# A change to a kernel

A Trainium2 kernel in Tile. Each change is traced through the code before it is run; then its result is given, and at the end why.

## The inputs

From the reference program:

~~~python
D_MODEL = 1024
BATCH = 1
SEQ = 256
DEPTH = 2
N_MIXERS = 4
HEAD_DIM = 64
N_HEADS = D_MODEL // HEAD_DIM
ROT_DIM = HEAD_DIM // 4
ROPE_THETA = 500000.0
Q_BLOCK = 128
DIL_CONFIGS = ((128, 1), (512, 4), (2048, 16))
N_HEADS_DIL = 8
DIL_GROUP_WIDTH = N_HEADS_DIL * HEAD_DIM
DIL_IN_WIDTH = len(DIL_CONFIGS) * 3 * DIL_GROUP_WIDTH
IDX_HEADS = 8
IDX_DIM = 64
TOPK_TOKENS = 256
DSA_IN_WIDTH = 3 * D_MODEL + IDX_HEADS * IDX_DIM + IDX_DIM + IDX_HEADS
MOBA_BLOCK = 256
MOBA_TOPK = 3
MOBA_Q_CHUNK = 32
D_FF = 4 * D_MODEL
PLE_DIM = 256
EPS = 1e-6
GRID_W = 64
CTX_LEN = 256
ROPE_THETA_2 = 10000.0
N_MOD = 6
MLA_HEADS = 8
MLA_NOPE = 64
MLA_ROPE = 32
MLA_V = 64
MLA_Q_RANK = 384
MLA_KV_RANK = 256
POOL_WINDOWS = (2, 4, 8, 16)
POOL_WIDTH = 512
POOL_GROUP = POOL_WIDTH // len(POOL_WINDOWS)
MIX0_IN = MLA_Q_RANK + MLA_KV_RANK + MLA_ROPE + POOL_WIDTH
MIX0_OUT = MLA_HEADS * MLA_V + POOL_WIDTH
GQA_HEADS = 8
GQA_KV_HEADS = 2
GQA_HEAD_DIM = 128
D_FF_2 = 2816
CONV_W = 3
def setup_inputs(seed=0):
    out = dict(first_inputs(seed))
    for name, value in second_inputs(seed + 1).items():
        if name != "x":
            out[name + "_2"] = value
    return out
def setup_inputs(seed=0):
    import zlib
    import numpy as np
    out = dict(_drawn_inputs(seed))
    spreads = {}
    factors = {'g_ple': 7.303,
     'ctx_2': 2.94,
     'b_mod_2': 2.848,
     'mla_g_q_2': 8.0,
     'mla_g_kv_2': 8.0,
     'pool_scale_2': 6.97,
     'gqa_g_q_2': 8.0,
     'gqa_g_k_2': 8.0,
     'ffn_conv_b_2': 8.0}
    for name, (base, spread) in spreads.items():
        noise = np.random.default_rng([zlib.crc32(name.encode()), seed]).standard_normal(out[name].shape)
        drawn = base * np.exp(spread * noise) if base else spread * noise
        out[name] = __import__('jax').numpy.asarray(drawn.astype(out[name].dtype))
    for name, factor in factors.items():
        out[name] = (out[name] * factor).astype(out[name].dtype)
    return out
~~~

## The kernel

This version passes the check below. Parts that the changes do not touch are left out, as marked.

~~~python
from contextlib import ExitStack
import numpy as np
import concourse.bass as bass
import concourse.tile as tile
from concourse import mybir
from concourse._compat import with_exitstack
F32 = mybir.dt.float32
F32R = mybir.dt.float32r
BF16 = mybir.dt.bfloat16
I32 = mybir.dt.int32
AF = mybir.ActivationFunctionType
ALU = mybir.AluOpType
# ... lines 13 to 16 left out
T = 256
# ... lines 18 to 20 left out
NCH = FF2 // 128
EPS = 1e-6
NEG = -1.0e30
# ... lines 24 to 31 stand in the diff
def shape_constants():
    p = np.arange(128)
    c = np.zeros((128, C_END), np.float32)
    c[:, C_ID:C_ID + 128] = np.eye(128)
    c[:, C_NU:C_NU + 128] = np.where(p[:, None] >= p[None, :], -1.0, 0.0)
    c[:, C_NO:C_NO + 128] = -1.0
    q = np.arange(T)
    c[:, C_SB:C_SB + 256] = np.where(p[:, None] < q[None, :], 0.0, NEG)
    c[:, C_SB + 256:C_SB + 384] = np.where(p[:, None] < p[None, :], 0.0, NEG)
    for g, (window, dil) in enumerate(DIL):
        for qt, off, n in ((0, C_D0, 128), (1, C_D1, 256)):
# ... lines 43 to 45 left out
    c[:, C_IF:C_IF + 8] = np.float32(500000.0) ** (-np.arange(0, 16, 2, dtype=np.float32) / np.float32(16))
    def axial(rope_dim):
        n = rope_dim // 4
        t = np.arange(T)
# ... lines 50 to 53 left out
    ca, sa = axial(32)
# ... lines 55 to 57 left out
    c[:, C_A:C_A + 32] = pack(ca)
# ... lines 59 to 63 left out
    t = np.arange(T)
    pool = np.zeros((4, T, T), np.float32)
    for g, w in enumerate(POOL_WINDOWS):
        lo = np.clip(t - w // 2, 0, T)
        hi = np.clip(t - w // 2 + w, 0, T)
        s = np.arange(T)[:, None]
        m = ((s >= lo[None, :]) & (s < hi[None, :])) / (hi - lo)[None, :].astype(np.float64)
        pool[g] = m - np.eye(T)
    return {"const_a": c, "const_pool": pool}
def pi_parts(m):
# ... lines 74 to 76 left out
    for _ in range(2):
# ... lines 78 to 80 left out
        parts.append(float(v))
        rest -= v
    parts.append(float(np.float32(rest)))
    return float(np.float32(1.0 / two_pi)), parts
@with_exitstack
def two_block_kernel(ctx: ExitStack, tc: tile.TileContext, a: dict, out: bass.AP, dbg=None):
    nc = tc.nc
    dbg = dbg or {}
    act, vec, gp, pe = nc.scalar, nc.vector, nc.gpsimd, nc.tensor
    const = ctx.enter_context(tc.tile_pool(name="const", bufs=1))
    wsp = ctx.enter_context(tc.tile_pool(name="wsp", bufs=4))
    whp = ctx.enter_context(tc.tile_pool(name="whp", bufs=3))
    mainp = ctx.enter_context(tc.tile_pool(name="mainp", bufs=8))
    tmpp = ctx.enter_context(tc.tile_pool(name="tmpp", bufs=2))
    rowp = ctx.enter_context(tc.tile_pool(name="rowp", bufs=3))
    smallp = ctx.enter_context(tc.tile_pool(name="smallp", bufs=8))
    fillp = ctx.enter_context(tc.tile_pool(name="fillp", bufs=1))
    dramp = ctx.enter_context(tc.tile_pool(name="dramp", bufs=1, space=DRAM))
    accp = ctx.enter_context(tc.tile_pool(name="accp", bufs=2, space=PSUM))
    mmp = ctx.enter_context(tc.tile_pool(name="mmp", bufs=2, space=PSUM))
    fxp = ctx.enter_context(tc.tile_pool(name="fxp", bufs=2, space=PSUM))
    def acc2():
        return accp.tile([128, 1024], F32, tag="acc", name="acc")
    def mm1():
        return mmp.tile([128, 512], F32, tag="mm", name="mm")
    def fx1():
        return fxp.tile([128, 512], F32, tag="fx", name="fx")
# ... lines 108 to 114 left out
    ident = const.tile([128, 128], F32, name="ident")
    ident_b = const.tile([128, 128], BF16, name="ident_b")
    nu = const.tile([128, 128], F32R, name="nu")
    no = const.tile([128, 128], F32R, name="no")
    sbm = const.tile([128, 384], BF16, name="sbm")
    dm0 = const.tile([128, 384], BF16, name="dm0")
    dm1 = const.tile([128, 768], BF16, name="dm1")
    misc = const.tile([128, C_END - C_IF], F32, name="misc")
# ... lines 123 to 136 left out
    def stage():
        return wsp.tile([128, 1024], F32, tag="ws", name="ws")
    def wload(parts, n):
        st = stage()
# ... lines 141 to 148 left out
        h = whp.tile([128, 1024], F32R, tag="wh", name="wh")
        l = whp.tile([128, 1024], F32R, tag="wl", name="wl")
        act.copy(out=h[:, 0:n], in_=st[:, 0:n])
        vec.tensor_sub(out=l[:, 0:n], in0=st[:, 0:n], in1=f32(h[:, 0:n]))
# ... lines 153 to 163 left out
        act.copy(out=h, in_=src)
        vec.tensor_sub(out=l, in0=src, in1=f32(h))
    def row(src):
        t = rowp.tile([128, 1024], F32, tag="row", name="row")
        n = src.shape[-1]
        nc.sync.dma_start(out=t[:, 0:n], in_=src.partition_broadcast(128))
        return t[:, 0:n]
    def tmp(shape=(128, 1024)):
        n = int(np.prod(shape[1:]))
        return tmpp.tile([128, 1024], F32, tag="t4", name="t4")[:, 0:n]
    def rstd_of(ss, n, w):
        v = small(w)
        vec.tensor_scalar(out=v, in0=ss, scalar1=1.0 / n, scalar2=EPS, op0=ALU.mult, op1=ALU.add)
# ... lines 177 to 184 left out
    def flip_group(src, grp, tt, bank):
        th, tl = grp
        cn = th.shape[1]
# ... lines 188 to 192 left out
    def to_T(src, f, tt, bank):
        c0 = 0
        for grp in f.groups:
# ... lines 196 to 198 left out
    def norm_one(src, g, shift, f, tt, bank):
# ... lines 200 to 203 left out
        c0 = 0
        for grp in f.groups:
# ... lines 206 to 214 left out
    class Feat:
        def __init__(self, alloc, n, name, paired=False):
            self.H, self.L, self.groups = [], [], []
            per = 2 if paired else 4
            for c0 in range(0, n, per):
                cn = min(per, n - c0)
# ... lines 221 to 227 left out
                for c in range(cn):
                    self.H.append(th[:, c, :])
                    self.L.append(tl[:, c, :])
# ... lines 231 to 234 left out
    def c4(shape, dt, name):
        return fillp.tile(shape, dt, tag="c4", name=name, bufs=12)
    def tok_blocks(y, us, blocks, first, last):
        for tt in range(2):
# ... lines 239 to 244 left out
    def lin_tok(u, n, w, order=None, y=None):
# ... lines 246 to 248 left out
        while i < n:
# ... lines 250 to 255 left out
    queues = {"ctx": [], "mod": [], "main": []}
    credit = {"ctx": 0.0, "mod": 0.0, "main": 0.0}
# ... lines 258 to 263 stand in the diff
            open_banks[q] = w < 0
            credit[q] -= abs(w)
        except StopIteration:
            open_banks[q] = False
            queues[q].pop(0)
            if q == "mod":
                credit[q] = 0.0
    def clean(q):
        while open_banks[q]:
            fill_step(q)
    def fill(n, q="ctx"):
        if q in rival:
            clean(rival[q])
        credit[q] += n
        while credit[q] > 0 and queues[q]:
            fill_step(q)
        if not queues[q]:
            credit[q] = 0.0
    def drain(g, q="ctx"):
        while g in queues[q]:
            fill(1 - credit[q], q)
    def drain_main():
# ... lines 286 to 310 stand in the diff
        nc.sync.dma_start(out=cr[8:16, :], in_=a["c_ctx_2"].rearrange("(k p) -> k p", p=128))
        ps = fx1()
        pe.transpose(ps[:, 0:16], cr[0:16, :], ident[0:16, 0:16])
# ... lines 314 to 325 stand in the diff
        vec.tensor_copy(out=pf, in_=pi)
        ang = small(16)
        for tt in range(2):
            vec.tensor_scalar(out=ang[:, tt * 8:tt * 8 + 8], in0=misc_at(C_IF, 8), scalar1=pf[:, tt:tt + 1],
                              scalar2=None, op0=ALU.mult)
        magic = 12582912.0
        for m in (1024.0, 1.0):
            inv, parts = pi_parts(m)
            k = small(16)
            vec.tensor_scalar(out=k, in0=ang, scalar1=inv, scalar2=None, op0=ALU.mult)
            vec.tensor_scalar(out=k, in0=k, scalar1=magic, scalar2=None, op0=ALU.add)
            vec.tensor_scalar(out=k, in0=k, scalar1=-magic, scalar2=None, op0=ALU.add)
            for c in parts:
                nxt = small(16)
                vec.scalar_tensor_tensor(out=nxt, in0=k, scalar=-c, in1=ang, op0=ALU.mult, op1=ALU.add)
                ang = nxt
        lim = 3.1415925
        vec.tensor_scalar(out=ang, in0=ang, scalar1=lim, scalar2=-lim, op0=ALU.min, op1=ALU.max)
        ab = small(16)
# ... lines 345 to 350 stand in the diff
            nc.sync.dma_start(out=cr[66:88, :], in_=a["ffn_conv_b_2"][i].rearrange("(c p) -> c p", p=128))
            ps = fx1()
            pe.transpose(ps[:, 0:88], cr[0:88, :], ident[0:88, 0:88])
            vec.tensor_copy(out=cvw[i], in_=ps[:, 0:88])
        cr = tmp((128, 128))
        nc.sync.dma_start(out=cr[0:4, :], in_=a["pool_scale_2"].rearrange("b (c p) -> (b c) p", p=128))
        ps = fx1()
# ... lines 358 to 364 stand in the diff
        for grp in grps:
            bt = fillp.tile([128, 512], F32, tag="xd", name="gvb", bufs=2)
            gp.memset(bt, 0.0)
            src = a["b_mod_2"][i, grp * 2048:(grp + 1) * 2048].rearrange("(q n) -> q n", q=4)
            for q in range(4):
                nc.sync.dma_start(out=bt[32 * q:32 * q + 2, :], in_=src[q, :].partition_broadcast(2))
            ps = fx1()
            for kc in range(8):
                for hf in range(2):
                    st = stage()
                    c0 = grp * 2048 + hf * 1024
                    nc.sync.dma_start(out=st, in_=w[kc * 128:(kc + 1) * 128, c0:c0 + 1024])
                    for q2 in range(2):
                        q = hf * 2 + q2
                        pe.matmul(ps[32 * q:32 * q + 32, :], cst[:, kc, :], st[:, q2 * 512:(q2 + 1) * 512],
                                  start=kc == 0, stop=kc == 7)
                yield -1.0
            mt = tmp((128, 512))
            vec.scalar_tensor_tensor(out=mt, in0=ps, scalar=one_t[:, grp:grp + 1], in1=bt, op0=ALU.add, op1=ALU.add)
# ... lines 384 to 395 stand in the diff
        vec.tensor_add(out=h[:, tt, :], in0=h[:, tt, :], in1=t)
    def stick(u):
        w_in, w_out = a["w_in_sb"][0], a["w_out_sb"][0]
        with tc.tile_pool(name="sb", bufs=2) as p:
            o = Feat(m4, 8, "o", paired=True)
            qkv = {}
            def proj(g):
                qT = p.tile([128, 2, T], F32, tag="qT", name="qT")
                kT = p.tile([128, 2, T], F32, tag="kT", name="kT")
                v = p.tile([128, 2, 256], F32, tag="v", name="v")
                for part, dst in ((0, qT), (1, kT)):
                    blocks = [wblock(w_in, b * 4, 4, part * D + g * 256, 256) for b in range(2)]
                    ps = mm1()
                    for c in range(2):
                        for kc in range(8):
                            bh, bl = blocks[kc // 4]
                            s = slice(c * 128, (c + 1) * 128)
                            mm3(ps[:, c * 256:(c + 1) * 256], bh[:, kc % 4, s], bl[:, kc % 4, s],
                                u.H[kc], u.L[kc], kc == 0, kc == 7)
                        if c == 0:
                            yield -2.6
                    pv = ps.rearrange("p (c t) -> p c t", c=2)
                    if part == 0:
                        act.mul(out=dst, in_=pv, mul=0.125)
                    else:
                        vec.tensor_copy(out=dst, in_=pv)
                    yield 2.6
                blocks = [wblock(w_in, b * 4, 4, 2 * D + g * 256, 256) for b in range(2)]
                ps = mm1()
                for tt in range(2):
                    for kc in range(8):
                        bh, bl = blocks[kc // 4]
                        s = slice(tt * 128, (tt + 1) * 128)
                        mm3(ps[:, tt * 256:(tt + 1) * 256], u.H[kc][:, s], u.L[kc][:, s],
                            bh[:, kc % 4, :], bl[:, kc % 4, :], kc == 0, kc == 7)
                    if tt == 0:
                        yield -2.6
                act.copy(out=v, in_=ps.rearrange("p (t c) -> p t c", t=2))
                qkv[g] = (qT, kT, v)
                yield 2.6
            def attend(g):
                qT, kT, v = qkv.pop(g)
                zs, parts = [], []
                for j in range(2):
# ... lines 440 to 457 left out
                    vec.scalar_tensor_tensor(out=e, in0=zv, scalar=0.0, in1=e, op0=ALU.max, op1=ALU.add)
# ... lines 459 to 461 left out
                    parts.append((sh, sl))
                    if j == 0:
                        yield FILL["sb3"]
                yield FILL["sb1"]
                for j in range(2):
                    z = zs[j]
                    sh, sl = parts[j]
                    for hh in range(2):
                        for x in (sh, sl):
                            pe.matmul(z[:, hh, 128:256], no, x[:, hh, 256:384], start=False, stop=False,
                                      skip_group_check=True)
                            pe.matmul(z[:, hh, 0:384], nu, x[:, hh, :], start=False, stop=x is sl,
# ... lines 474 to 476 left out
                    yield FILL["sb2"]
                    ps = mm1()
# ... lines 479 to 483 left out
                                      start=kt == 0, stop=kt == 1)
                    o.put(2 * g + j, ps[:, 0:256])
# ... lines 486 to 491 stand in the diff
                for t in attend(g):
                    work(t)
                    if g < 3:
# ... lines 495 to 504 stand in the diff
            y = [acc2(), acc2()]
            hT = {}
            def up(g):
                blocks = [wblock(w1, b * 4, 4, g * 256, 256) for b in range(2)]
                ps = mm1()
                for c in range(2):
                    for kc in range(8):
                        bh, bl = blocks[kc // 4]
                        s = slice(c * 128, (c + 1) * 128)
                        mm3(ps[:, c * 256:(c + 1) * 256], bh[:, kc % 4, s], bl[:, kc % 4, s],
                            u.H[kc], u.L[kc], kc == 0, kc == 7)
                r = p.tile([128, 512], F32, tag="r", name="r")
                act.activation(out=r, in_=ps, func=AF.Relu)
                vec.tensor_mul(out=r, in0=r, in1=r)
                hh = p.tile([128, 2, T], F32R, tag="hh", name="hh")
                hl = p.tile([128, 2, T], F32R, tag="hl", name="hl")
                put_split(hh, hl, r.rearrange("p (c t) -> p c t", c=2))
                hT[g] = (hh, hl)
            def down(g):
                hh, hl = hT.pop(g)
                us = [(hh[:, c, :], hl[:, c, :]) for c in range(2)]
                if g == G - 1:
                    tok_blocks(y, us, [wblock(w2, 2 * g + c, 1, 0, 1024) for c in range(2)], False, True)
                else:
                    for c in range(2):
                        tok_blocks(y, us[c:c + 1], [wblock(w2, 2 * g + c, 1, 0, 1024)], g == 0 and c == 0, False)
            up(0)
            for g in range(G):
                if g + 1 < G:
# ... lines 534 to 545 stand in the diff
        for tt in range(2):
            t = tmp()
            act.activation(out=t, in_=y[tt], func=AF.Sigmoid)
            vec.tensor_mul(out=t, in0=t, in1=pw[:, tt, :])
            vec.tensor_add(out=h[:, tt, :], in0=h[:, tt, :], in1=t)
    def ple_in(i, p):
        pf = Feat(lambda s, d, n: p.tile(s, d, name=n), 2, "pf")
        for tt in range(2):
# ... lines 554 to 559 stand in the diff
            for tt in range(2):
                ps = mm1()
                for kc in range(2):
                    ts = slice(tt * 128, (tt + 1) * 128)
                    mm3(ps, pf.H[kc][:, ts], pf.L[kc][:, ts], bh[:, kc, :], bl[:, kc, :], kc == 0, kc == 1)
                act.copy(out=pw[:, tt, nh * 512:(nh + 1) * 512], in_=ps)
        return pw
    def softmax(ps, P, scale, hold=None):
        nm = small()
        vec.tensor_reduce(out=nm, in_=ps, axis=AX.X, op=ALU.max, negate=True)
        nb = small()
        vec.tensor_scalar(out=nb, in0=nm, scalar1=scale, scalar2=None, op0=ALU.mult)
# ... lines 572 to 574 left out
        vec.reciprocal(out=r, in_=s)
        vec.tensor_scalar(out=P, in0=P, scalar1=r, scalar2=None, op0=ALU.mult)
    def dilated(u):
        w_in, w_out = a["w_in_dil"][0], a["w_out_dil"][0]
        wv = w_in.rearrange("k (g r n) -> k g r n", g=3, r=3)
        with tc.tile_pool(name="dl", bufs=2) as p:
            o = Feat(m4, 4, "o", paired=True)
            keep = {}
            def proj(qr):
                v = p.tile([128, 2, 3, 128], F32, tag="v", name="v")
                qk = p.tile([128, 3, 512], F32, tag="qk", name="qk")
                for g in range(3):
                    ps = [mm1(), mm1()]
                    for kb in range(4):
                        parts = [(wv[(2 * kb + k) * 128:(2 * kb + k + 1) * 128, g, :, qr * 128:(qr + 1) * 128],
                                  (3, 128)) for k in range(2)]
                        bh, bl = wload(parts, 768)
                        for k in range(2):
                            kc = 2 * kb + k
                            for tt in range(2):
                                ts = slice(tt * 128, (tt + 1) * 128)
                                mm3(ps[tt][:, 0:384], u.H[kc][:, ts], u.L[kc][:, ts],
                                    bh[:, k * 384:(k + 1) * 384], bl[:, k * 384:(k + 1) * 384], kc == 0, kc == 7)
                        yield -1.95
                    tok = p.tile([128, 2, 4, 64], F32, tag="tok", name="tok")
                    for tt in range(2):
                        act.copy(out=tok[:, tt], in_=ps[tt][:, 0:256].rearrange("p (n d) -> p n d", n=4))
                        act.copy(out=v[:, tt, g, :], in_=ps[tt][:, 256:384])
                    c = rope_c.unsqueeze(2).to_broadcast([128, 2, 4, 8])
                    s = rope_s.unsqueeze(2).to_broadcast([128, 2, 4, 8])
                    x1, x2 = tok[:, :, :, 0:8], tok[:, :, :, 8:16]
                    r = [p.tile([128, 2, 4, 8], F32, tag=f"rp{k}", name="rp", bufs=1) for k in range(2)]
                    vec.tensor_tensor(out=r[0], in0=x2, in1=s, op=ALU.mult)
                    vec.tensor_tensor(out=r[1], in0=x1, in1=s, op=ALU.mult)
                    vec.tensor_tensor(out=x1, in0=x1, in1=c, op=ALU.mult)
                    vec.tensor_tensor(out=x2, in0=x2, in1=c, op=ALU.mult)
                    vec.tensor_tensor(out=x1, in0=x1, in1=r[0], op=ALU.subtract)
                    vec.tensor_tensor(out=x2, in0=x2, in1=r[1], op=ALU.add)
                    ps = mm1()
                    for part in range(2):
                        for tt in range(2):
                            c0 = part * 256 + tt * 128
                            pe.transpose(ps[:, c0:c0 + 128],
                                         tok[:, tt, 2 * part:2 * part + 2, :].rearrange("p n d -> p (n d)"), ident)
                    act.copy(out=qk[:, g, :], in_=ps)
                    yield 0.5
                keep[qr] = (v, qk)
            def attend(qr, bank):
# ... lines 623 to 654 left out
                for hh in range(2):
                    P = p.tile([128, 768], F32, tag="P", name="P")
                    softmax(scs[hh][:, 0:768], P, 0.125)
                    Ps.append(P)
                yield FILL["dl1"]
                for hh in range(2):
                    ps = bank()
                    for g in range(3):
                        pe.transpose(ps[:, g * 128:(g + 1) * 128], Ps[hh][:, g * 256:g * 256 + 128], ident)
                    vec.tensor_copy(out=PT0[hh][:, :, 128:256], in_=ps[:, 0:384].rearrange("p (g t) -> p g t", g=3))
                    ps = bank()
                    for g in range(3):
                        pe.transpose(ps[:, g * 128:(g + 1) * 128], Ps[hh][:, g * 256 + 128:g * 256 + 256], ident)
                    act.copy(out=PT1[:, hh], in_=ps[:, 0:384].rearrange("p (g t) -> p g t", g=3))
                    yield FILL["dl2"]
                ps = bank()
# ... lines 671 to 679 left out
                o.put(qr, ps[:, 0:256])
                yield FILL["dl3"]
            for _ in proj(0):
                pass
            clean("ctx")
# ... lines 685 to 694 stand in the diff
    mla_w = {n: a[n + "_2"][0] for n in ("mix0_w_in", "mla_w_uq", "mla_w_uk", "mla_w_uv", "mix0_w_out")}
    def acc_pair():
        t = acc2()
        return [t[:, 0:512], t[:, 512:1024]]
    def mm_pair():
        return [mm1(), mm1()]
    def fx_pair():
        return [fx1(), fx1()]
    def fx_half():
# ... lines 704 to 709 stand in the diff
            n = min(per, kn - k0)
            bh, bl = wblock(w, k0, n, c0, cn)
            for k in range(n):
                kc = k0 + k
                for tt in range(2):
# ... lines 715 to 720 stand in the diff
        xv = x.rearrange("p h (n two) -> p h n two", two=2)
        x0, x1 = xv[:, :, :, 0], xv[:, :, :, 1]
        cb = c.unsqueeze(1).to_broadcast([128, nh, npair])
        sb_ = s.unsqueeze(1).to_broadcast([128, nh, npair])
        t = [p.tile([128, nh, npair], F32, tag=f"rq{k}_{nh}", name="rq", bufs=1) for k in range(2)]
        vec.tensor_tensor(out=t[0], in0=x1, in1=sb_, op=ALU.mult)
        vec.tensor_tensor(out=t[1], in0=x0, in1=sb_, op=ALU.mult)
        vec.tensor_tensor(out=x0, in0=x0, in1=cb, op=ALU.mult)
        vec.tensor_tensor(out=x1, in0=x1, in1=cb, op=ALU.mult)
        vec.tensor_tensor(out=x0, in0=x0, in1=t[0], op=ALU.subtract)
        vec.tensor_tensor(out=x1, in0=x1, in1=t[1], op=ALU.add)
    def mla_gen(u, rope, p, alloc, bank, pair, score_pair, res, prev):
        def al(shape, name):
            return alloc(shape, F32, name)
        grow = al([128, 640], "grow")
# ... lines 736 to 739 left out
        ps = yield from lin_part(u, KC, mla_w["mix0_w_in"], 0, 384, pair)
        for tt in range(2):
            r = rstd(ps[tt][:, 0:384], 384)
            t = tmp((128, 384))
            vec.scalar_tensor_tensor(out=t, in0=ps[tt][:, 0:384], scalar=r, in1=gq, op0=ALU.mult, op1=ALU.mult)
            to_T(t, cq, tt, bank)
        yield 0.01
        ck = Feat(alloc, 2, "ck", paired=True)
        ktok = [al([128, 8, 96], "ktok") for _ in range(2)]
        kr = p.tile([128, 2, 32], F32, tag="kr", name="kr", bufs=1)
        ps = yield from lin_part(u, KC, mla_w["mix0_w_in"], 384, 288, pair)
        for tt in range(2):
# ... lines 752 to 762 left out
        for tt in range(2):
            act.copy(out=pt[:, tt, :], in_=ps[tt])
        yield 0.01
        def heads_T(srcs, dst, e):
            for hp in range(0, 4, 2):
                ps1 = bank()
# ... lines 769 to 777 left out
        qT = []
        for hf in range(2):
# ... lines 780 to 789 left out
        for tt in range(2):
# ... lines 791 to 794 left out
        for tt in range(2):
# ... lines 796 to 798 left out
        for hf in range(2):
# ... lines 800 to 803 left out
        cat = Feat(alloc, 8, "cat", paired=True)
        st = stage()
        pws = st[:, 0:512].rearrange("p (g c) -> p g c", g=4)
        nc.sync.dma_start(out=pws, in_=a["pool_w_2"][0].rearrange("g k c -> k g c"))
        for g2 in range(2):
            st = stage()
# ... lines 810 to 812 left out
            ps1 = bank()
# ... lines 814 to 839 left out
    def soft_heads(nh, nk, q, k, v, dv, scale, dst, p, al, bank, score_pair):
# ... lines 841 to 851 left out
        def flip(hd):
            PT = al([128, 2 * nk, T], "PT")
            for qt, P in enumerate(Ps.pop(hd)):
                ps1 = bank()
# ... lines 856 to 864 left out
        def values(hds):
            ps1 = bank()
# ... lines 867 to 892 left out
    def conv_chunk(i, f, ps, p, hh, hl):
# ... lines 894 to 896 left out
        act.activation(out=t, in_=g, func=AF.Identity, scale=cw[:, NCH + f:NCH + f + 1],
                       bias=cw[:, 3 * NCH + f:3 * NCH + f + 1])
        vec.scalar_tensor_tensor(out=t[:, 1:T], in0=g[:, 0:T - 1], scalar=cw[:, f:f + 1], in1=t[:, 1:T],
                                 op0=ALU.mult, op1=ALU.add)
        vec.scalar_tensor_tensor(out=t[:, 0:T - 1], in0=g[:, 1:T], scalar=cw[:, 2 * NCH + f:2 * NCH + f + 1],
                                 in1=t[:, 0:T - 1], op0=ALU.mult, op1=ALU.add)
        act.activation(out=t, in_=t, func=AF.Silu)
        vec.tensor_mul(out=t, in0=u, in1=t)
        put_split(hh, hl, t)
    def up_chunk(i, f, u, bank):
        w = a["ffn_w_up_2"][i].rearrange("k (r n) -> k r n", r=2)
        ps = bank()
        blocks = []
        for kb in range(2):
            parts = [(w[(4 * kb + k) * 128:(4 * kb + k + 1) * 128, :, f * 128:(f + 1) * 128], (2, 128))
                     for k in range(4)]
            blocks.append(wload(parts, 1024))
# ... lines 914 to 920 left out
    def ffn2(i, u):
        w2 = a["ffn_w_down_2"][i]
        with tc.tile_pool(name="f2", bufs=2) as p:
            y = [acc2(), acc2()]
# ... lines 925 to 932 stand in the diff
                tok_blocks(y, [hT.pop(f) for f in fs], [wblock(w2, f, 1, 0, 1024) for f in fs],
                           fs[0] == 0, fs[-1] == NCH - 1)
            up(0)
            for f in range(NCH):
                if f + 1 < NCH:
# ... lines 938 to 949 stand in the diff
    def xc_source(k):
        return a["ctx_2"][0] if k == 0 else xc_d[k - 1]
    def ctx_norm(k, i, m):
        g, sft = mod_row(i, 1, m + 1), mod_row(i, 1, m)
        u = Feat(c4, KC, "uc")
        for tt in range(2):
            t = c4([128, D], F32, "xc")
            nc.sync.dma_start(out=t, in_=xc_source(k)[tt * 128:(tt + 1) * 128, :])
            norm_one(t, g, sft, u, tt, fx1)
        return u
    def ctx_gen():
# ... lines 961 to 963 left out
        yield from mla_gen(u, False, fillp, c4, fx1, fx_pair, fx_half, res, None)
        ctxk.update(kT=res["kT"], v=res["v"])
        cat = res.pop("cat")
        stage_done["cat"] = True
        gate = c4([128, D], F32, "gate")
        nc.sync.dma_start(out=gate, in_=mod[0][1, 2 * D:3 * D].partition_broadcast(128))
        for nh in range(2):
            ps = yield from lin_part(cat, 8, mla_w["mix0_w_out"], nh * 512, 512, fx_pair)
            for tt in range(2):
                sl = slice(nh * 512, nh * 512 + 512)
                t = fillp.tile([128, 512], F32, tag="xd", name="xd", bufs=2)
# ... lines 975 to 980 left out
        yield 4.0
        f = [c4([128, D], F32, "fsum") for _ in range(2)]
# ... lines 983 to 988 stand in the diff
                yield -5.2
                conv_chunk(0, f0 + k, ps, fillp, hT.H[k], hT.L[k])
                yield 0.01
            for nh in range(2):
                ps = [fx1(), fx1()]
# ... lines 994 to 1001 left out
                for tt in range(2):
                    o = f[tt][:, nh * 512:(nh + 1) * 512]
                    if gi == 0:
                        vec.tensor_copy(out=o, in_=ps[tt])
# ... lines 1006 to 1011 stand in the diff
            nc.sync.dma_start(out=t, in_=xc_d[0][tt * 128:(tt + 1) * 128, :])
            vec.tensor_mul(out=f[tt], in0=f[tt], in1=gate)
            vec.tensor_add(out=t, in0=t, in1=f[tt])
            nc.sync.dma_start(out=xc_d[1][tt * 128:(tt + 1) * 128, :], in_=t)
    def gain_row(p, src):
        t = p.tile([128, 128], F32, tag="gr", name="gr", bufs=1)
        nc.sync.dma_start(out=t, in_=src.partition_broadcast(128))
        return t
    def gain_tables(p, grow):
        ct = p.tile([128, 2, 64, 2], F32, tag="gct", name="gct", bufs=2)
        sn = p.tile([128, 2, 64, 2], F32, tag="gsn", name="gsn", bufs=2)
        gv = grow.rearrange("p (n two) -> p n two", two=2)
        for tt in range(2):
            vec.tensor_tensor(out=ct[:, tt].rearrange("p n two -> p (n two)"), in0=cc_t[:, tt, :], in1=grow, op=ALU.mult)
            vec.scalar_tensor_tensor(out=sn[:, tt, :, 0], in0=sc_t[:, tt, :], scalar=-1.0, in1=gv[:, :, 1],
                                     op0=ALU.mult, op1=ALU.mult)
            vec.tensor_tensor(out=sn[:, tt, :, 1], in0=sc_t[:, tt, :], in1=gv[:, :, 0], op=ALU.mult)
        return ct, sn
    def head_rstd(ps, nh, r):
        ss = small(nh)
        j = tmpp.tile([128, 1024], BF16, tag="junk", name="junk", bufs=1)
# ... lines 1033 to 1044 left out
        vec.tensor_tensor(out=x, in0=ps.rearrange("p (h d) -> p h d", h=nh), in1=flat, op=ALU.mult)
        vec.tensor_tensor(out=x, in0=x, in1=A.rearrange("p h n two -> p h (n two)"), op=ALU.add)
    def gqa_kv_gen(u, rope, p, al, bank, pair, res):
        kv = al([128, 4, T], F32, "gkv")
        kT, v = kv[:, 0:2, :], kv[:, 2:4, :]
        kt = al([128, 2, 2, 128], F32, "gkt")
        grow = gain_row(p, a["gqa_g_k_2"][0])
        tables = gain_tables(p, grow) if rope else None
        ps = yield from lin_part(u, KC, a["gqa_w_in_2"][0], 1024, 512, pair)
        for tt in range(2):
            r = head_rstd(ps[tt], 2, None)
            act.copy(out=v[:, tt, :], in_=ps[tt][:, 256:512])
            if rope:
                gain_rope(kt[:, tt], ps[tt][:, 0:256], 2, tt, tables)
            else:
                vec.tensor_tensor(out=kt[:, tt], in0=ps[tt][:, 0:256].rearrange("p (h d) -> p h d", h=2),
                                  in1=grow.unsqueeze(1).to_broadcast([128, 2, 128]), op=ALU.mult)
            vec.tensor_tensor(out=kt[:, tt], in0=kt[:, tt], in1=r.unsqueeze(2).to_broadcast([128, 2, 128]),
                              op=ALU.mult)
        yield 0.01
        ps1 = bank()
        for hh in range(2):
            for tt in range(2):
                o = hh * 256 + tt * 128
                pe.transpose(ps1[:, o:o + 128], kt[:, tt, hh, :], ident)
        vec.tensor_copy(out=kT.rearrange("p h t -> p (h t)"), in_=ps1)
        res["kT"], res["v"] = kT, v
        yield 1.0
    gctx = {}
    def ctx1_gen():
        u = ctx_norm(2, 1, 0)
        yield 4.0
        stage_done["ctx1n"] = True
        yield from gqa_kv_gen(u, False, fillp, c4, fx1, fx_pair, gctx)
    def gqa(u):
        w_in, w_out = a["gqa_w_in_2"][0], a["gqa_w_out_2"][0]
        with tc.tile_pool(name="gq", bufs=2) as p:
            o = Feat(m4, 8, "o", paired=True)
            lat = {}
            def al(shape, dt, name):
                return p.tile(shape, dt, tag="qt" if name == "gkt" else name, name=name, bufs=2 if name == "PT" else 1)
            qTs, rqs = {}, {}
            q_tables = gain_tables(p, gain_row(p, a["gqa_g_q_2"][0]))
            def proj(hf, pair):
                qt_ = p.tile([128, 2, 4, 128], F32, tag="qt", name="qt", bufs=1)
                qT = p.tile([128, 4, T], F32, tag="qT", name="qT")
                rq = p.tile([128, 2, 4], F32, tag="rq", name="rq")
                ps = yield from lin_part(u, KC, w_in, hf * 512, 512, pair)
                for tt in range(2):
                    r = head_rstd(ps[tt], 4, None)
# ... lines 1095 to 1111 stand in the diff
            drain_main()
            drain(g_ctx1)
            keys = (gctx, lat)
            def attend(hf, score_pair):
                qT, rq = qTs[hf], rqs[hf]
                return soft_heads(
                    4, 2, lambda hd, qt: qT[:, hd, qt * 128:(qt + 1) * 128], lambda hd, n: keys[n]["kT"][:, hf, :],
                    lambda hd, n, kt: keys[n]["v"][:, kt, hf * 128:(hf + 1) * 128], 128,
                    lambda hd, qt: rq[:, qt, hd:hd + 1], (o, hf * 4), p, lambda s, n: al(s, F32, n), mm1, score_pair)
            queues["main"].append(proj(1, fx_pair))
            for w in attend(0, acc_pair):
                work(FILL["gq0"] * w)
            drain_main()
            y = [acc2(), acc2()]
            def out_gen():
# ... lines 1127 to 1129 left out
            queues["main"].append(out_gen())
            for w in attend(1, fx_pair):
                work(FILL["gq0"] * w)
# ... lines 1133 to 1137 left out
    def main_norm(g, shift=None):
        u = Feat(m4, KC, "u")
        for tt in range(2):
            norm_one(h[:, tt, :], g, shift, u, tt, mm1)
        return u
    g_ctx, g_ctx1 = ctx_gen(), ctx1_gen()
# ... lines 1144 to 1153 stand in the diff
        for tt in range(2):
            post_norm(y[tt], g, tt)
# ... lines 1156 to 1170 stand in the diff
            u = main_norm(row(a["g_mix_pre"][1]))
            fill(FILL["ple"])
    u = main_norm(mod_row(0, 0, 1), mod_row(0, 0, 0))
    fill(FILL["ple"])
    while "kT" not in ctxk:
        fill(1)
    with tc.tile_pool(name="ml", bufs=1) as p:
        res = {}
        def lat_alloc(shape, dt, name):
            if name in ("qT", "kT", "cat"):
                return m4(shape, dt, name)
# ... lines 1182 to 1187 stand in the diff
            u = main_norm(mod_row(1, 0, 1), mod_row(1, 0, 0))
            fill(FILL["pre2"])
            y = gqa(u)
        g = mod_row(i, 0, 2)
        for tt in range(2):
            gated_add(y[tt], g, tt)
        save(f"xl{i}a", h)
# ... lines 1195 to 1203 stand in the diff
        save(f"xl{i}b", h)
    g = row(a["g_final_2"])
    for tt in range(2):
        r = rstd(h[:, tt, :], D)
        t = tmp()
        vec.scalar_tensor_tensor(out=t, in0=h[:, tt, :], scalar=r, in1=g, op0=ALU.mult, op1=ALU.mult)
        nc.sync.dma_start(out=out[0, tt * 128:(tt + 1) * 128, :], in_=t)
_INS = ["x", "p", "positions", "w_in_sb", "w_out_sb", "w_in_dil", "w_out_dil", "g_mix_pre", "g_mix_post",
# ... lines 1212 to 1215 left out
def build(inputs, dbg_names=()):
# ... lines 1217 to 1224 left out
    out = nc.dram_tensor("out_0", (1, T, D), F32, kind="ExternalOutput").ap()
    dbg = {n: nc.dram_tensor("dbg_" + n, (T, D), F32, kind="ExternalOutput").ap() for n in dbg_names}
# ... lines 1227 to 1234 left out
~~~

## The check

Each version is built for the chip and then run in the instruction-level simulator with its race detector on. The run must end, and the outputs must be finite and agree with the reference within bounds. A version can fail by a data race, a semaphore race, a deadlock, NaN or inf, wrong values, a read of memory that it has not written, or a refusal by the build. The simulator fills memory that was never written with NaN and refuses most reads of bytes that still belong to an earlier tile. Tile gives a tile its slot at its first write; tiles of one tag take their slots in the order in which the code first writes them, while other ready work may be reordered; a deadlock over slots is found when the kernel is built. The race detector takes semaphore waits and drains, with what follows from them, as order. Queue order serves between TensorE's matmuls and transposes, except in the row-tile case below; on another engine it does not order a compute instruction's write after an earlier compute instruction's read, whatever the distance. It also counts as data races, when nothing orders them, two engines on one PSUM bank and 32-partition quadrant, reads included; two matmuls from different row tiles of one tiling mode into one bank and quadrant; and two Pool instructions in which different Q7 cores both read or both write the same 16 partitions, the cores being counted from each operand's start partition. A wait on an engine's compute instruction covers its earlier compute instructions. Most reads of SBUF or PSUM bytes last written under another tensor's name are refused, padding included.

## Change 1, to the kernel above

~~~diff
--- before.py
+++ after.py
@@ -24,8 +24,8 @@
 POOL_WINDOWS = (2, 4, 8, 16)
 PBUFS = 4
 FILL = dict(sb1=5.0, sb2=1.5, sb3=1.0, sb_end=6.0, mix=10.0, post=8.0, ple=10.0,
-            dl0=4.0, dl1=6.0, dl2=2.0, dl3=3.0, dl4=3.0, dl_end=8.0,
-            mp=1.0, ma=1.0, pre2=10.0, f2=10.0, f1c=8.0, sbm=0.8, m0=2.0, f2c=4.0, gq0=1.0)
+            dl0=4.0, dl1=6.0, dl2=2.0, dl3=3.0, dl4=3.0, dl_end=8.0, dlm=1.0, dp=8.0, dd=0.0, dm=8.0,
+            mp=1.0, ma=1.0, pre2=10.0, f2=10.0, f1c=8.0, sbm=0.8, m0=2.0, f2c=4.0, gq0=0.75)
 DIL = ((128, 1), (512, 4), (2048, 16))
 C_ID, C_NU, C_NO, C_SB, C_D0, C_D1 = 0, 128, 256, 384, 768, 1152
 C_IF, C_A, C_C1, C_S1, C_ONE, C_END = 1920, 1928, 1992, 2248, 2376, 2380
@@ -258,6 +258,7 @@
     open_banks = {"ctx": False, "mod": False, "main": False}
     rival = {"ctx": "mod", "mod": "ctx"}
     ctx_ok = [True]
+    dense = [0.0]
     def fill_step(q):
         try:
             w = next(queues[q][0])
@@ -286,25 +287,31 @@
         while queues["main"]:
             fill_step("main")
         credit["main"] = 0.0
+    def until_dense(n):
+        clean("mod")
+        while queues["ctx"] and dense[0] < n:
+            fill_step("ctx")
+        credit["ctx"] = 0.0
     def work(n):
         if queues["main"]:
             fill(n, "main")
         elif ctx_ok[0]:
             fill(n)
     h = const.tile([128, 2, D], F32, name="h")
-    for tt in range(2):
-        nc.sync.dma_start(out=h[:, tt, :], in_=a["x"][0, tt * 128:(tt + 1) * 128, :])
-    st = stage()
     ca = a["const_a"]
-    nc.sync.dma_start(out=st[:, 0:768], in_=ca[:, 0:768])
-    nc.sync.dma_start(out=misc, in_=ca[:, C_IF:C_END])
-    vec.tensor_copy(out=ident, in_=st[:, C_ID:C_ID + 128])
-    vec.tensor_copy(out=ident_b, in_=st[:, C_ID:C_ID + 128])
-    vec.tensor_copy(out=nu, in_=st[:, C_NU:C_NU + 128])
-    vec.tensor_copy(out=no, in_=st[:, C_NO:C_NO + 128])
-    vec.tensor_copy(out=sbm, in_=st[:, C_SB:C_SB + 384])
+    nc.sync.dma_start(out=h[:, 0, :], in_=a["x"][0, 0:128, :])
+    nc.sync.dma_start(out=ident, in_=ca[:, C_ID:C_ID + 128])
+    g_first = row(a["g_mix_pre"][0])
+    nc.sync.dma_start(out=h[:, 1, :], in_=a["x"][0, 128:256, :])
     gp.memset(neghalf, -0.5)
     gp.memset(halfpi, float(np.pi / 2))
+    def setup_masks():
+        st = stage()
+        nc.sync.dma_start(out=st[:, 0:640], in_=ca[:, C_NU:C_NU + 640])
+        vec.tensor_copy(out=ident_b, in_=ident)
+        vec.tensor_copy(out=nu, in_=st[:, 0:128])
+        vec.tensor_copy(out=no, in_=st[:, 128:256])
+        vec.tensor_copy(out=sbm, in_=st[:, 256:640])
     def setup_cond():
         cr = tmp((128, 128))
         nc.sync.dma_start(out=cr[0:8, :], in_=a["c_2"].rearrange("b (k p) -> (b k) p", p=128))
@@ -314,12 +321,7 @@
         gp.memset(cst, 0.0)
         act.activation(out=cst[:, :, 0:2], in_=ps[:, 0:16].rearrange("p (r k) -> p k r", r=2), func=AF.Silu)
     def setup_later():
-        st = stage()
-        nc.sync.dma_start(out=st[:, 0:384], in_=ca[:, C_D0:C_D0 + 384])
-        vec.tensor_copy(out=dm0, in_=st[:, 0:384])
-        st = stage()
-        nc.sync.dma_start(out=st[:, 0:768], in_=ca[:, C_D1:C_D1 + 768])
-        vec.tensor_copy(out=dm1, in_=st[:, 0:768])
+        nc.sync.dma_start(out=misc, in_=ca[:, C_IF:C_END])
         pi = smallp.tile([128, 2], I32, name="posi")
         nc.sync.dma_start(out=pi, in_=a["positions"].rearrange("b (t p) -> p (b t)", p=128))
         pf = small(2)
@@ -345,6 +347,13 @@
         act.activation(out=ab, in_=ang, func=AF.Abs)
         act.activation(out=rope_s.rearrange("p t n -> p (t n)"), in_=ang, func=AF.Sin)
         act.activation(out=rope_c.rearrange("p t n -> p (t n)"), in_=ab, func=AF.Sin, scale=-1.0, bias=halfpi)
+    def setup_last():
+        st = stage()
+        nc.sync.dma_start(out=st[:, 0:384], in_=ca[:, C_D0:C_D0 + 384])
+        vec.tensor_copy(out=dm0, in_=st[:, 0:384])
+        st = stage()
+        nc.sync.dma_start(out=st[:, 0:768], in_=ca[:, C_D1:C_D1 + 768])
+        vec.tensor_copy(out=dm1, in_=st[:, 0:768])
         for i in range(2):
             cr = tmp((128, 128))
             nc.sync.dma_start(out=cr[0:66, :], in_=a["ffn_conv_w_2"][i].rearrange("j (c p) -> (j c) p", p=128))
@@ -358,7 +367,9 @@
         pe.transpose(ps[:, 0:4], cr[0:4, :], ident[0:4, 0:4])
         vec.tensor_copy(out=pscale, in_=ps[:, 0:4])
     mod = [dramp.tile([2, 6 * D], F32, name=f"mod{i}") for i in range(2)]
+    mod_done = set()
     def mod_row(i, r, m):
+        assert (i, m // 2) in mod_done
         return row(mod[i][r, m * D:(m + 1) * D])
     def gemv_gen(i, grps):
         w = a["w_mod_2"][i]
@@ -384,12 +395,13 @@
             for q in range(4):
                 c0 = grp * 2048 + q * 512
                 nc.sync.dma_start(out=mod[i][:, c0:c0 + 512], in_=mt[32 * q:32 * q + 2, :])
+            mod_done.add((i, grp))
             yield 0.1
     def post_norm(y, g, tt):
         r = rstd(y, D)
         t = tmp()
-        vec.scalar_tensor_tensor(out=t, in0=y, scalar=r, in1=g, op0=ALU.mult, op1=ALU.mult)
-        vec.tensor_add(out=h[:, tt, :], in0=h[:, tt, :], in1=t)
+        vec.tensor_mul(out=t, in0=y, in1=g)
+        vec.scalar_tensor_tensor(out=h[:, tt, :], in0=t, scalar=r, in1=h[:, tt, :], op0=ALU.mult, op1=ALU.add)
     def gated_add(y, g, tt):
         t = tmp()
         vec.tensor_mul(out=t, in0=y, in1=g)
@@ -486,6 +498,10 @@
                     yield FILL["sb3"]
             for _ in proj(0):
                 pass
+            setup_masks()
+            setup_cond()
+            setup_later()
+            fill(FILL["m0"], "mod")
             for g in range(4):
                 if g < 3:
                     queues["main"].append(proj(g + 1))
@@ -495,10 +511,11 @@
                         fill(FILL["sbm"], "mod")
                 drain_main()
             drain(g_mod0a, "mod")
-            fill(FILL["sb_end"])
+            setup_last()
+            until_dense(FILL["sb_end"])
             y = lin_tok(o, 8, w_out)
         return y
-    def ffn1(i, u):
+    def ffn1(i, u, before_end):
         w1, w2 = a["w_ff_in"][i], a["w_ff_out"][i]
         G = FF1 // 256
         with tc.tile_pool(name="ff", bufs=2) as p:
@@ -534,12 +551,13 @@
                     up(g + 1)
                 if i == 1 or g_mod0b in queues["mod"]:
                     fill(1, "mod")
-                else:
+                elif g < G - 3:
                     fill(FILL["f1c"])
+                elif g == G - 3:
+                    until_dense(8)
+                if g == G - 2:
+                    before_end()
                 down(g)
-            if i == 0:
-                while "cat" not in stage_done:
-                    fill(1)
         return y
     def ple(i, u, pw):
         y = lin_tok(u, KC, a["w_ple_gate"][i])
@@ -554,6 +572,8 @@
             t = p.tile([128, 256], F32, tag="pin", name="pin", bufs=2)
             nc.sync.dma_start(out=t, in_=a["p"][i, 0, tt * 128:(tt + 1) * 128, :])
             to_T(t, pf, tt, mm1)
+        return pf
+    def ple_mm(i, p, pf):
         pw = p.tile([128, 2, D], F32, name="pw")
         for nh in range(2):
             bh, bl = wblock(a["w_ple"][i], 0, 2, nh * 512, 512)
@@ -685,10 +705,14 @@
             for qr in range(4):
                 if qr < 3:
                     queues["main"].append(proj(qr + 1))
-                ctx_ok[0] = qr == 3
+                ctx_ok[0] = qr == 3 and not queues["mod"]
                 for t in attend(qr, fx1 if qr < 3 else mm1):
                     work(t)
+                    if qr < 3:
+                        fill(FILL["dlm"], "mod")
                 drain_main()
+            ctx_ok[0] = True
+            until_dense(FILL["dd"])
             fill(FILL["dl_end"])
             y = lin_tok(o, 4, w_out)
         return y
@@ -704,6 +728,9 @@
         t = fx1()
         return [t[:, 0:256], t[:, 256:512]]
     def lin_part(u, kn, w, c0, cn, pair):
+        if pair is fx_pair:
+            dense[0] = 6 * kn * cn / 2400.0
+            yield 0.0
         ps = pair()
         per = max(1, 1024 // cn)
         for k0 in range(0, kn, per):
@@ -715,6 +742,8 @@
                     ts = slice(tt * 128, (tt + 1) * 128)
                     mm3(ps[tt][:, 0:cn], u.H[kc][:, ts], u.L[kc][:, ts], bh[:, k, :], bl[:, k, :],
                         kc == 0, kc == kn - 1)
+            if pair is fx_pair:
+                dense[0] -= 6 * n * cn / 2400.0
             yield -6 * n * cn / 2400.0
         return ps
     def rope_pairs(x, nh, npair, c, s, p):
@@ -925,8 +954,8 @@
             hT = {}
             def up(f):
                 ps = up_chunk(i, f, u, mm1)
-                hh = p.tile([128, T], F32R, tag="hh", name="hh")
-                hl = p.tile([128, T], F32R, tag="hl", name="hl")
+                hh = p.tile([128, T], F32R, tag="hh", name="hh", bufs=3)
+                hl = p.tile([128, T], F32R, tag="hl", name="hl", bufs=3)
                 conv_chunk(i, f, ps, p, hh, hl)
                 hT[f] = (hh, hl)
             def down(fs):
@@ -938,12 +967,21 @@
                     up(f + 1)
                 if i == 0 and g_mod1 in queues["mod"]:
                     fill(1, "mod")
-                elif i == 0:
-                    fill(FILL["f2c"])
-                if f < NCH - 2:
+                elif i == 0 and f < NCH - 3:
+                    credit["ctx"] += FILL["f2c"]
+                    while credit["ctx"] > 0 and not ctx1_ready():
+                        fill_step("ctx")
+                elif i == 0 and f == NCH - 3:
+                    while not ctx1_ready():
+                        fill_step("ctx")
+                    credit["ctx"] = 0.0
+                if f < NCH - 3:
                     down([f])
+            down([NCH - 3])
             down([NCH - 2, NCH - 1])
         return y
+    def ctx1_ready():
+        return "ctx1n" in stage_done and dense[0] > 8
     xc_d = [dramp.tile([T, D], F32, name=f"xc{i}") for i in range(2)]
     ctxk = {}
     stage_done = {}
@@ -983,6 +1021,8 @@
         w2 = a["ffn_w_down_2"][0]
         groups = [(0, 4), (4, 4), (8, 4), (12, 4), (16, 4), (20, 2)]
         for gi, (f0, fn) in enumerate(groups):
+            dense[0] = 20.0 if gi + 1 < len(groups) else 5.0
+            yield 0.0
             hT = Feat(c4, 4, "hc")
             for k in range(fn):
                 ps = up_chunk(0, f0 + k, u, fx1)
@@ -1006,6 +1046,7 @@
                     else:
                         vec.tensor_add(out=o, in0=ps[tt], in1=o)
                 yield 0.01
+        dense[0] = 0.0
         gate = mod_row(0, 1, 5)
         for tt in range(2):
             t = c4([128, D], F32, "xc")
@@ -1095,17 +1136,15 @@
                     vec.tensor_scalar(out=rq[:, tt, :], in0=r, scalar1=float(128 ** -0.5), scalar2=None, op0=ALU.mult)
                     gain_rope(qt_[:, tt], ps[tt], 4, tt, q_tables)
                 yield 0.01
-                for h0 in range(0, 4, 2):
+                for tt in range(2):
                     ps1 = mm1()
-                    for hh in range(2):
-                        for tt in range(2):
-                            c0 = hh * 256 + tt * 128
-                            pe.transpose(ps1[:, c0:c0 + 128], qt_[:, tt, h0 + hh, :], ident)
-                    act.copy(out=qT[:, h0:h0 + 2, :].rearrange("p h t -> p (h t)"), in_=ps1)
+                    for hh in range(4):
+                        pe.transpose(ps1[:, hh * 128:(hh + 1) * 128], qt_[:, tt, hh, :], ident)
+                    act.copy(out=qT[:, :, tt * 128:(tt + 1) * 128], in_=ps1.rearrange("p (h t) -> p h t", h=4))
                     yield 0.5
                 qTs[hf], rqs[hf] = qT, rq
             g0 = proj(0, acc_pair)
-            kvg = gqa_kv_gen(u, True, p, al, mm1, mm_pair, lat)
+            kvg = gqa_kv_gen(u, True, p, al, mm1, acc_pair, lat)
             queues["main"].extend([g0, kvg])
             while lat.get("kT") is None:
                 fill_step("main")
@@ -1144,10 +1183,7 @@
     g_mod0a, g_mod0b, g_mod1 = gemv_gen(0, (0, 1)), gemv_gen(0, (2,)), gemv_gen(1, range(3))
     queues["mod"].extend([g_mod0a, g_mod0b, g_mod1])
     queues["ctx"].extend([g_ctx, g_ctx1])
-    setup_cond()
-    u = main_norm(row(a["g_mix_pre"][0]))
-    fill(FILL["m0"], "mod")
-    setup_later()
+    u = main_norm(g_first)
     for i in range(2):
         y = stick(u) if i == 0 else dilated(u)
         g = row(a["g_mix_post"][i])
@@ -1156,15 +1192,17 @@
         save(f"h{i}a", h)
         u = main_norm(row(a["g_ffn_pre"][i]))
         fill(FILL["mix"])
-        y = ffn1(i, u)
         with tc.tile_pool(name="pl", bufs=1) as p:
+            pf = []
+            y = ffn1(i, u, lambda: pf.append(ple_in(i, p)))
+            pw = ple_mm(i, p, pf[0])
             g = row(a["g_ffn_post"][i])
             for tt in range(2):
                 post_norm(y[tt], g, tt)
             save(f"h{i}b", h)
             u = main_norm(row(a["g_ple"][i]))
-            pw = ple_in(i, p)
             fill(FILL["post"])
+            until_dense(FILL["dp"])
             ple(i, u, pw)
         save(f"h{i}c", h)
         if i == 0:
@@ -1182,6 +1220,7 @@
             return p.tile(shape, dt, tag="l4", name=name, bufs=7)
         for w in mla_gen(u, True, p, lat_alloc, mm1, acc_pair, acc_pair, res, ctxk):
             fill(FILL["ma"] * abs(w) if "v" in res else FILL["mp"] * abs(w))
+        until_dense(FILL["dm"])
         y = lin_tok(res["cat"], 8, mla_w["mix0_w_out"])
     for i in range(2):
         if i == 1:
@@ -1195,9 +1234,6 @@
         u = main_norm(mod_row(i, 0, 4), mod_row(i, 0, 3))
         fill(FILL["f2"])
         y = ffn2(i, u)
-        if i == 0:
-            while "ctx1n" not in stage_done:
-                fill(1)
         g = mod_row(i, 0, 5)
         for tt in range(2):
             gated_add(y[tt], g, tt)
~~~

### Trace

1. Hunks in order.
- Constants: new `FILL` keys; `gq0` 0.75.
- `dense`, `until_dense`: a new pump of the ctx queue that calls `clean("mod")` only.
- Start: `ident` arrives by DMA; `g_first` is loaded early; `setup_masks` takes one "ws" slot.
- `setup_later` split: `misc` and the rope tables stay; dm0, dm1, `cvw`, `pscale` move to `setup_last` (tags "ws", "t4", "fx").
- `mod_done` and an assert in `mod_row`.
- `post_norm`: operand order.
- `stick`: setups follow `proj(0)`; `setup_last()` follows the drain of `g_mod0a`.
- `ffn1`/`ple_in`/`ple_mm`: pool "pl" opens around "ff"; `before_end` callback.
- `dilated`, `lin_part`, ctx FFN, MLA, `ffn2`: pacing; "hh"/"hl" get bufs=3.
- `gqa`: transposes grouped by tt; `kvg` uses `acc_pair`.

2. Mask offsets. `ca[:, C_NU:C_NU + 640]` covers columns 128 to 767. NU is at 0:128, NO at 128:256, SB at 256:640. These match 128, 256, 384 less 128. `ident` is F32 and its DMA is F32, so no cast is asked of the sync queue. It is issued before the first norm's transposes, and Tile orders them by data.

3. Is `misc` written before its readers? `main_norm(g_first)` has no shift, and `proj(0)` in `stick` prints no use of it. `setup_later()` stands before `fill(FILL["m0"], "mod")`, so `one_t`, if it is a slice of `misc`, is written first. `cst` is written in `setup_cond()`, also before that fill. The definition of `one_t` is left out.

4. `post_norm`: t = y*g, then h = t*r + h. The product is the same up to rounding. Only the first instruction has a PSUM tensor input, and it has just one; the Trainium skill's page "PSUM — Partial Sum Buffer" allows at most one for VectorE.

5. Does ctx run in `stick` before its mod rows exist? For g < 3 the main queue holds `proj(g + 1)`, with total cost 3*5.2 = 15.6. `attend` yields sb3, sb1, then sb2, sb3 twice: 1+5+1.5+1+1.5+1 = 11. Main therefore never runs dry before `drain_main()`, and `work` does not reach ctx until g = 3.

6. The mod queue by then. `fill(2.0)` takes two steps, leaving credit 0. Each of g = 0, 1, 2 gives six fills of 0.8, so 14.4 in all. The remaining cost of `g_mod0a` is 6 + 0.1 + 8 + 0.1 = 14.2. Before the last fill 13.6 has been granted and 14.1 spent, so credit is -0.5. The last fill makes it 0.3; the step yielding 0.1 leaves 0.2, still positive, so another step is taken. It raises StopIteration: `queues[q].pop(0)`, credit 0, `open_banks["mod"]` False. Hence `g_mod0a` is gone from the queue after g = 2, and (0,0), (0,1) are in `mod_done`. The assert holds for `ctx_norm`.

7. At g = 3 main is empty, so `work` grants ctx 11 units. The head of `ctx_gen` (961 to 963) is left out; `ctx1_gen` shows the likely form, a norm and `yield 4.0`. Then `lin_part(u, KC, ..., 0, 384, pair)` with `fx_pair`: `yield 0.0`, then four steps of 6*2*384/2400 = 1.92. Running cost: 4, 4, 5.92, 7.84, 9.76, 11.68. At 9.76 the 11 units are not all spent, so the fourth step runs and ctx stops at 11.68. Its last yield is negative, so `open_banks["ctx"]` is True. Both "fx" slots hold the pair, and none of the reads that follow (`rstd`, `scalar_tensor_tensor`) has been issued.

8. If the head yielded nothing, the stop would fall elsewhere: 7.68, 7.69, then the 288-column part with steps 2.16, 2.16, 1.44 gives 9.85, 12.01. The pair is again open, in the middle of its accumulation.

9. Does anything close that pair before `setup_last()`? `drain(g_mod0a, "mod")` loops `while g in queues[q]`; by step 6 it is not there, so the loop body, whose `fill` would call `clean("ctx")`, never runs. Next is `setup_last()`, with no `clean("ctx")` in front. `until_dense` comes after it, and cleans only "mod".

10. Inside `setup_last`, three times: `cr = tmp((128, 128))`, DMAs into it, `ps = fx1()`, `pe.transpose(ps..., cr...)`. "fx" has bufs=2, both taken by ctx. The first `ps` needs the release of ctx's first bank. Could the ctx work simply be moved ahead of the blocked transpose? Its remaining reads are in `rstd` and, after `t = tmp((128, 384))`, in `scalar_tensor_tensor(out=t, in0=ps[tt]...)`. That `t` is tag "t4", bufs=2, and tiles of one tag are first written in code order. The order is cr0, cr1, cr2, t.

11. The cycle: cr0 and cr1 fill both "t4" slots until their transposes run; those transposes need "fx" slots; the "fx" slots are freed only after `t` reads them; `t` needs a "t4" slot after cr2, which itself waits for cr0. Reordering other ready work does not break this, because every edge is a slot or a data dependence. In the earlier version those transposes ran before ctx had begun, and the matching point held only `fill(FILL["sb_end"])`, which advances ctx itself.

12. Remaining places, briefly. `setup_last`'s "ws" stages (dm0, dm1) depend only on DMA and VectorE, so they drain. `gqa`: `g0` and `kvg` take one "acc" slot each of two. The new copy `qT[:, :, tt*128:...]` matches the (h, t) shape of `ps1`. `ple_in` within `ffn1` uses `mm1` banks after `up` has read its own. `down([NCH - 3])` is still before the last pair, and three "hh" buffers cover chunks 19, 20, 21. Apart from `setup_last`'s "ws" stages, none of these precedes step 11.

13. Weighing: the one fault found is a slot cycle between "fx" and "t4", met in block 0's `stick`, and it does not depend on timing. The uncertain part is the unprinted head of `ctx_gen`, which sets where ctx stops; with 4.0 the cycle is complete. The forecast is a deadlock found when the kernel is built.

Verdict before the run: it deadlocks (chance of passing: 9 in 100).

### Result

The version deadlocked.

~~~text
DeadlockException: Deadlock detected!
Tile t4_1557 (needed by I-1558, InstDMACopy from kernel.py::365) is waiting for a slot of tag 't4' (without tag= or offset=, a tile's tag is its name) of pool 'tmpp' (bufs=2); all of that tag's slots are held by t4_1545, t4_1551.
Tile row_4330 (needed by I-4331, InstDMACopy from kernel.py::169) is waiting for a slot of tag 'row' (without tag= or offset=, a tile's tag is its name) of pool 'rowp' (bufs=3); all of that tag's slots are held by row_1843, row_1865, row_4308.
Tile xd_4464 (needed by I-4465, InstDMACopy from kernel.py::1013) is waiting for a slot of tag 'xd' (without tag= or offset=, a tile's tag is its name) of pool 'fillp' (bufs=2); all of that tag's slots are held by gvb_2140, xd_4458.
Tile fx_1548 (needed by I-1549, InstMatmult from kernel.py::362) is waiting for a slot of tag 'fx' (without tag= or offset=, a tile's tag is its name) of pool 'fxp' (bufs=2); all of that tag's slots are held by fx_1431, fx_1432.
Tile wh_1700 (needed by I-1702, InstTensorCopy from kernel.py::151) is waiting for a slot of tag 'wh' (without tag= or offset=, a tile's tag is its name) of pool 'whp' (bufs=3); all of that tag's slots are held by wh_1600, wh_1624, wh_1648.
Tile ws_1770 (needed by I-1771, InstDMACopy from kernel.py::147) is waiting for a slot of tag 'ws' (without tag= or offset=, a tile's tag is its name) of pool 'wsp' (bufs=4); all of that tag's slots are held by ws_1698, ws_1716, ws_1734, ws_1752.
If the tiles on a line above must be live at the same time, raise bufs= for their tag or give some of them another tag.
  line 1268, in kernel: nc, arrays = build(inputs)
  line 1263, in build: with tile.TileContext(nc) as tc:
~~~

## Trying a fix

Steps 7 to 11 found this. fx_1431 and fx_1432 are the open ctx pair; fx_1548 is the first transpose of `setup_last`; t4_1545 and t4_1551 hold its two convolution rows, so t4_1557 waits at line 365, ahead of ctx's `t`. The pair's reads must come before `setup_last()`.

~~~diff
--- before.py
+++ after.py
@@ -512,4 +512,5 @@
                 drain_main()
             drain(g_mod0a, "mod")
+            clean("ctx")
             setup_last()
             until_dense(FILL["sb_end"])
~~~

`clean("ctx")` runs the generator to its `yield 0.01`, so both banks are read before `setup_last` asks for "fx" or "t4". `until_dense` would have taken those steps anyway: an exhausted part leaves `dense` near 0, below 6. It also resets the credit, so later emission and its asserts are unchanged. The other message lines are likely consequences. A second cycle or a race hidden behind this one remains possible, in `dilated` or the overlapping "pl" and "ff" pools. Chance of passing: 82 in 100.

The patched version passed the check.

The run confirms that the "fx" and "t4" cycle is gone and that the pools "pl" and "ff" and `dilated` hide no second fault the check reports; the patched version was not run on a chip. The call cures the fault. It gives up only issuing `setup_last` inside the open pair. That the other message lines were consequences fits the pass. Where ctx stopped still rests on left-out lines.

## Why change 1 failed

The deciding rule, from the check's statement of Tile and consistent with the message, is that tiles of one tag get slots in the order of their first writes. ctx's `t` therefore could not pass the three `cr` tiles. In the starting kernel these transposes ran in `setup_later()`, before ctx had begun.

On a chip. The build stops while the instructions are being ordered, so no program exists and nothing reaches a chip.

The trace in hindsight. The forecast was right, and by the right cause; steps 9 to 11 decided it, and their arithmetic in steps 6 to 8 recounts as given. One slip: step 1 says that `misc` stays in `setup_later`, but the diff moves its load there from the start of the kernel. The forecast does not rest on this, and step 3 treats the load as standing in `setup_later()`.

Step 7 guessed `yield 4.0` from the left-out head of `ctx_gen`, and step 8 covered the case without it. The left-out lines 736 to 739 of `mla_gen` were passed over, and step 3 left `one_t` open. The deadlock and the pass of the patched version bear out that an "fx" pair was held there; they do not show at which yield ctx stopped.

To carry over. When set-up code that takes tiles from shared tags is moved to a point where a paused generator may hold slots, check whether the work that frees those slots needs a tile that comes behind the set-up's own tiles of some tag, while the set-up needs the held slots. Closing the generator's bank-holding stretch first removes that cycle. A drain of a generator already out of its queue does not do that.
